# A change to a kernel

A Trainium2 kernel in Tile for eight cores. Each change is traced through the code before it is run; then its result is given, and at the end why.

## The inputs

From the reference program:

~~~python
D_MODEL = 1024
BATCH = 1
SEQ = 1024
DEPTH = 1
HEAD_DIM = 64
FOX_HEADS = 8
FOX_WIDTH = FOX_HEADS * HEAD_DIM
DIFF_HEADS = 4
DIFF_QK_DIM = 64
DIFF_V_DIM = 2 * DIFF_QK_DIM
DIFF_WIDTH = DIFF_HEADS * DIFF_V_DIM
MIX_WIDTH = FOX_WIDTH + DIFF_WIDTH
D_FF = ((8 * D_MODEL + 767) // 768) * 256
BLOCK_Q = 128
EPS = 1e-6
NEG_INF = -1e30
SPLIT_SIZES = (
    FOX_WIDTH,
    FOX_WIDTH,
    FOX_WIDTH,
    FOX_HEADS,
    2 * DIFF_HEADS * DIFF_QK_DIM,
    2 * DIFF_HEADS * DIFF_QK_DIM,
    DIFF_WIDTH,
)
IN_WIDTH = sum(SPLIT_SIZES)
MIX_WIDTH_2 = D_MODEL
POOL_WIDTH = MIX_WIDTH_2 // 2
POOL_WINDOWS = (2, 4, 8, 16)
N_POOL_GROUPS = len(POOL_WINDOWS)
POOL_GROUP = POOL_WIDTH // N_POOL_GROUPS
NA_WIDTH = MIX_WIDTH_2 - POOL_WIDTH
NA_HEAD_DIM = 64
NA_HEADS = NA_WIDTH // NA_HEAD_DIM
GRID_W = 64
WIN_ROWS = 8
WIN_COLS = 16
COL_BLOCK = 16
COL_BAND = 2 * WIN_COLS
N_COL_BLOCKS = GRID_W // COL_BLOCK
D_FF_2 = 4 * D_MODEL
IN_WIDTH_2 = POOL_WIDTH + 3 * NA_WIDTH
def setup_float32(seed=0):
    out = dict(first_inputs(seed))
    for name, value in second_inputs(seed + 1).items():
        if name != "x":
            out[name + "_2"] = value
    return out
def setup_float32(seed=0):
    import zlib
    import numpy as np
    out = dict(_drawn_inputs(seed))
    spreads = {}
    factors = {'lambda_k1': 3.017,
     'lambda_q2': 3.182,
     'diff_norm_g': 4.685,
     'ffn_norm_g': 4.048,
     'norm_mix_g_2': 4.786,
     'norm_mlp_g_2': 3.349,
     'final_g_2': 2.875}
    for name, (base, spread) in spreads.items():
        noise = np.random.default_rng([zlib.crc32(name.encode()), seed]).standard_normal(out[name].shape)
        drawn = base * np.exp(spread * noise) if base else spread * noise
        out[name] = __import__('jax').numpy.asarray(drawn.astype(out[name].dtype))
    for name, factor in factors.items():
        out[name] = (out[name] * factor).astype(out[name].dtype)
    return out
def setup_inputs():
    return {k: jnp.asarray(v).astype(jnp.bfloat16) for k, v in setup_float32(0).items()}
~~~

## The kernel

This version passes the check below.

~~~python
import concourse.bass as bass
from concourse import mybir
from concourse.kernels.custom_comms.mesh import tile_mesh_allgather_device, tile_mesh_alltoall_device
F32 = mybir.dt.float32
BF = mybir.dt.bfloat16
FH = mybir.dt.float16
AF = mybir.ActivationFunctionType
ALU = mybir.AluOpType
AX = mybir.AxisListType
G = [list(range(8))]
C8 = ("core_a", "core_b", "hbm")
EPS = 1e-6
NEG = -1e30
def input_shard_spec():
    return {
        "b_forget": (None, C8),
        "w_gate": (None, None, C8),
        "w_up": (None, None, C8),
        "w_down": (None, C8, None),
        "rpb_2": (None, C8, None, None),
        "w_up_2": (None, None, C8),
        "w_down_2": (None, C8, None),
    }
def kernel(tc, ins, outs):
    nc = tc.nc
    with (
        tc.sbuf_pool(name="cst", bufs=1) as cst,
        tc.sbuf_pool(name="wts", bufs=1) as wts,
        tc.sbuf_pool(name="big", bufs=1) as big,
        tc.sbuf_pool(name="wk", bufs=3) as wk,
        tc.psum_pool(name="ps", bufs=6) as psp,
        tc.psum_pool(name="tp", bufs=2) as tpp,
        tc.tile_pool(name="dr", bufs=1, space=bass.MemoryType.DRAM) as drp,
    ):
        _body(tc, nc, ins, outs, cst, wts, big, wk, psp, tpp, drp)
def _body(tc, nc, ins, outs, cst, wts, big, wk, psp, tpp, drp):
    V, A, P, T, S = nc.vector, nc.scalar, nc.gpsimd, nc.tensor, nc.sync
    def ps():
        return psp.tile([128, 512], F32, name="ps")
    def tpb(dt=FH):
        return tpp.tile([128, 1024], dt, name="tp")
    def tpf():
        return tpp.tile([128, 512], F32, name="tp")
    late = []
    def after(b, a):
        tc.add_manual_dep(b.ins, a.ins.name, mybir.DependencyInfo(mybir.DependencyClass.NoSync, mybir.DependencyReason.DATA), reason="order")
        return b
    def chain(*xs_):
        for a, b in zip(xs_, xs_[1:]):
            after(b, a)
        return xs_[-1]
    A.preload_act_table_set("natural_log_exp_and_others")
    def col(name, ap, k):
        t_ = cst.tile([128, k], BF, name=name)
        (S if late else A).dma_start(out=t_[:], in_=ap.rearrange("(k p) -> p k", p=128))
        f_ = cst.tile([128, k], F32, name=name + "f")
        late.append(lambda: P.tensor_copy(f_[:], t_[:]))
        return f_
    def bcast(name, ap, n, eng=A):
        t_ = cst.tile([128, n], BF, name=name)
        eng.dma_start(out=t_[:], in_=ap.rearrange("(o n) -> o n", o=1).broadcast_to([128, n]))
        return t_
    x_d = ins["x"][0]
    xa = wts.tile([128, 8192], BF, name="xa")
    xs = [xa[:, t * 1024:(t + 1) * 1024] for t in range(8)]
    def load_x(ts_):
        for t in ts_:
            S.dma_start(out=xs[t], in_=x_d[t * 128:(t + 1) * 128, :])
    load_x(range(4))
    ident = cst.tile([128, 128], BF, name="ident")
    identh = cst.tile([128, 128], FH, name="identh")
    identf = cst.tile([128, 128], F32, name="identf")
    onesb = cst.tile([128, 128], BF, name="onesb")
    onesf = cst.tile([128, 128], F32, name="onesf")
    epst = cst.tile([128, 1], F32, name="epst")
    P.memset(onesb[:], 1.0)
    P.affine_select(out=ident[:], in_=onesb[:], pattern=[[1, 128]], compare_op=ALU.is_equal, fill=0.0, base=0, channel_multiplier=-1)
    P.memset(onesf[:], 1.0)
    P.memset(epst[:], EPS)
    eps2 = cst.tile([128, 1], F32, name="eps2")
    P.memset(eps2[:], EPS * EPS)
    P.affine_select(out=identf[:], in_=onesf[:], pattern=[[1, 128]], compare_op=ALU.is_equal, fill=0.0, base=0, channel_multiplier=-1)
    g_mix = col("g_mix", ins["mix_norm_g"][0], 8)
    sp = S.partition_id()
    w_in = ins["w_in"][0].rearrange("(k p) n -> p k n", p=128)
    W0 = wts.tile([128, 3072], BF, name="W0")
    WA0 = W0[:, 0:2048].rearrange("p (k n) -> p k n", k=8)
    for o, c in ((0, 0), (64, 1544), (128, 512), (192, 2056)):
        S.dma_start(out=WA0[:, :, o:o + 64], in_=w_in[:, :, bass.ds(sp * 64 + c, 64)])
    WF = wts.tile([128, 8, 64], BF, name="WF")
    WD = wts.tile([128, 8, 128], BF, name="WD")
    WL = wts.tile([128, 8, 1], BF, name="WL")
    S.dma_start(out=WD[:], in_=w_in[:, :, bass.ds((sp // 2) * 128 + 2568, 128)])
    S.dma_start(out=WF[:], in_=w_in[:, :, bass.ds(sp * 64 + 1024, 64)])
    S.dma_start(out=WL[:], in_=w_in[:, :, bass.ds(sp + 1536, 1)])
    load_x(range(4, 8))
    bfg = bcast("bfg", ins["b_forget"][0], 1, S)
    lams = [bcast(n, ins[n][0], 64, S) for n in ("lambda_q1", "lambda_k1", "lambda_q2", "lambda_k2")]
    WA = wts.tile([128, 8, 256], FH, name="WA")
    WV = wts.tile([128, 8, 193], FH, name="WV")
    late.pop()()
    late.append(lambda: None)
    P.tensor_copy(identh[:], ident[:])
    mhalf = cst.tile([128, 4], F32, name="mhalf")
    P.memset(mhalf[:], -0.5)
    trif = cst.tile([128, 128], F32, name="trif")
    P.affine_select(out=trif[:], in_=onesf[:], pattern=[[1, 128]], compare_op=ALU.is_ge, fill=0.0, base=0, channel_multiplier=-1)
    cmask = cst.tile([128, 128], BF, name="cmask")
    zb = cst.tile([128, 128], BF, name="zb")
    P.memset(zb[:], 0.0)
    P.affine_select(out=cmask[:], in_=zb[:], pattern=[[-1, 128]], compare_op=ALU.is_ge, fill=NEG, base=0, channel_multiplier=1)
    tab = cst.tile([128, 8, 2], F32, name="tab")
    for h in range(4):
        P.memset(tab[:, 2 * h:2 * h + 2, 0:1], 2.0 ** (-2.0 * (h + 1)))
        P.memset(tab[:, 2 * h:2 * h + 2, 1:2], float(2 ** h))
    vp = V.partition_id()
    my = cst.tile([128, 2], F32, name="my")
    V.tensor_copy(my[:], tab[:, bass.ds(vp, 1), :].rearrange("p a b -> p (a b)"))
    hT = big.tile([128, 8, 1024], BF, name="hT")
    junk = wk.tile([128, 1024], BF, name="junk", bufs=1)
    ss8 = cst.tile([128, 8], F32, name="ss8")
    r8 = cst.tile([128, 8], F32, name="r8")
    rb = big.tile([128, 1024], F32, name="rb")
    def rsq(a_, name):
        l = wk.tile([128, a_.shape[1]], F32, name=name + "l", bufs=2)
        r = wk.tile([128, a_.shape[1]], F32, name=name, bufs=2)
        A.activation(out=l[:], in_=a_, func=AF.Ln, bias=epst[:, 0:1])
        A.activation(out=r[:], in_=l[:], func=AF.Exp, scale=-0.5)
        return r
    def pow_half(a_, n, name):
        r = wk.tile([128, n], F32, name=name, bufs=4)
        P.tensor_tensor(out=r[:], in0=a_, in1=mhalf[:, 0:n], op=ALU.pow)
        return r
    dv = []
    def xpose(t):
        pt = tpb(BF)
        for k in range(8):
            T.transpose(pt[:, k * 128:(k + 1) * 128], xs[t][:, k * 128:(k + 1) * 128], ident[:])
        dv.append(V.tensor_copy(hT[:, :, t * 128:(t + 1) * 128], pt[:].rearrange("p (k j) -> p k j", k=8)))
        A.activation(out=junk[:], in_=xs[t], func=AF.Square, scale=1.0 / 32, accum_out=ss8[:, t:t + 1])
    def rms(hf):
        c4 = slice(hf * 4, hf * 4 + 4)
        cs = slice(hf * 512, hf * 512 + 512)
        l = wk.tile([128, 4], F32, name="l8", bufs=2)
        A.activation(out=l[:], in_=ss8[:, c4], func=AF.Ln, bias=epst[:, 0:1])
        A.activation(out=r8[:, c4], in_=l[:], func=AF.Exp, scale=-0.5)
        pb = tpf()
        for j in range(4):
            t = hf * 4 + j
            T.matmul(pb[:, j * 128:(j + 1) * 128], lhsT=r8[:, t:t + 1].broadcast_to([128, 128]), rhs=identf[:], start=True, stop=True)
        A.copy(rb[:, cs], pb[:])
    qf = big.tile([128, 1024], FH, name="qf")
    kf = big.tile([128, 1024], FH, name="kf")
    qd = big.tile([128, 1024], FH, name="qd")
    kd = big.tile([128, 1024], FH, name="kd")
    vt = big.tile([128, 8, 194], FH, name="vt")
    z = big.tile([128, 8], F32, name="z")
    def proj_qk(hf):
        cs = slice(hf * 512, hf * 512 + 512)
        for wo, (a, b), sc in ((0, (qf, qd), 0.125), (128, (kf, kd), 1.0)):
            p_ = ps()
            for k in range(8):
                T.matmul(p_[:], lhsT=WA[:, k, wo:wo + 128], rhs=hT[:, k, cs], start=(k == 0), stop=(k == 7))
            V.scalar_tensor_tensor(out=b[64:128, cs], in0=p_[64:128, :], scalar=sc, in1=rb[64:128, cs], op0=ALU.mult, op1=ALU.mult)
            V.scalar_tensor_tensor(out=a[0:64, cs], in0=p_[0:64, :], scalar=sc, in1=rb[0:64, cs], op0=ALU.mult, op1=ALU.mult)
    def proj_v(hf):
        for t in range(4 * hf, 4 * hf + 4):
            p_ = ps()
            for k in range(8):
                T.matmul(p_[:, 0:193], lhsT=hT[:, k, t * 128:(t + 1) * 128], rhs=WV[:, k, :], start=(k == 0), stop=(k == 7))
            A.activation(out=vt[:, t, 1:193], in_=p_[:, 0:192], func=AF.Copy, scale=r8[:, t:t + 1])
            V.scalar_tensor_tensor(out=z[:, t:t + 1], in0=p_[:, 192:193], scalar=r8[:, t:t + 1], in1=bfg[:], op0=ALU.mult, op1=ALU.add)
    for t in range(4):
        xpose(t)
    for k in range(8):
        dv.append(V.tensor_scalar(WA[:, k, :], WA0[:, k, :], g_mix[:, k:k + 1], None, op0=ALU.mult))
    rms(0)
    proj_qk(0)
    for k in range(8):
        dv.append(V.tensor_scalar(WV[:, k, 64:192], WD[:, k, :], g_mix[:, k:k + 1], None, op0=ALU.mult))
    dv.append(V.tensor_tensor(out=WV[:, :, 0:64], in0=WF[:], in1=g_mix[:].unsqueeze(2).broadcast_to([128, 8, 64]), op=ALU.mult))
    dv.append(V.tensor_tensor(out=WV[:, :, 192:193], in0=WL[:], in1=g_mix[:].unsqueeze(2), op=ALU.mult))
    for t in range(4, 8):
        xpose(t)
    rms(1)
    chain(*dv)
    P.memset(qd[0:64, :], 0.0)
    P.memset(qd[0:8, :], 64.0)
    P.memset(kd[0:64, :], 0.0)
    P.memset(vt[:, :, 0:1], 1.0)
    P.memset(vt[:, :, 193:194], 1.0)
    proj_v(0)
    Wo = wts.tile([128, 8, 1024], BF, name="Wo")
    S.dma_start(out=Wo[:], in_=ins["w_out"][0].rearrange("(k p) n -> p k n", p=128))
    Wgu = wts.tile([128, 16 * 352], BF, name="Wgu")
    Wg = Wgu[:, 0:2816].rearrange("p (k n) -> p k n", k=8)
    Wu = Wgu[:, 2816:5632].rearrange("p (k n) -> p k n", k=8)
    S.dma_start(out=Wg, in_=ins["w_gate"][0].rearrange("(k p) n -> p k n", p=128))
    S.dma_start(out=Wu, in_=ins["w_up"][0].rearrange("(k p) n -> p k n", p=128))
    FT = (128, 128, 96)
    Wd = wts.tile([128, 3, 1024], BF, name="Wd")
    for i, n in enumerate(FT):
        S.dma_start(out=Wd[0:n, i, :], in_=ins["w_down"][0][i * 128:i * 128 + n, :])
    w_in2 = ins["w_in_2"][0].rearrange("(k p) n -> p k n", p=128)
    W2 = wts.tile([128, 8, 256], BF, name="W2")
    for o, c in ((0, 512), (64, 1024), (128, 1536), (192, 0)):
        S.dma_start(out=W2[:, :, o:o + 64], in_=w_in2[:, :, bass.ds(sp * 64 + c, 64)])
    Wo2 = wts.tile([128, 8, 1024], BF, name="Wo2")
    S.dma_start(out=Wo2[:], in_=ins["w_out_2"][0].rearrange("(k p) n -> p k n", p=128))
    Wp = wts.tile([128, 4, 128], BF, name="Wp")
    S.dma_start(out=Wp[:], in_=ins["w_pool_2"][0].rearrange("g c d -> c g d"))
    Wu2 = wts.tile([128, 8, 512], BF, name="Wu2")
    S.dma_start(out=Wu2[:], in_=ins["w_up_2"][0].rearrange("(k p) n -> p k n", p=128))
    Wd2 = wts.tile([128, 4, 1024], BF, name="Wd2")
    S.dma_start(out=Wd2[:], in_=ins["w_down_2"][0].rearrange("(k p) n -> p k n", p=128))
    g_ffn = col("g_ffn", ins["ffn_norm_g"][0], 8)
    g_dif = col("g_dif", ins["diff_norm_g"][0], 1)
    g_mix2 = col("g_mix2", ins["norm_mix_g_2"][0], 8)
    g_mlp2 = col("g_mlp2", ins["norm_mlp_g_2"][0], 8)
    psc = col("psc", ins["pool_scale_2"][0], 4)
    g_fin = col("g_fin", ins["final_norm_g"], 8)
    gfin2 = bcast("gfin2", ins["final_g_2"], 1024, S)
    gd8 = cst.tile([128, 1], F32, name="gd8")
    ggm = cst.tile([128, 8], F32, name="ggm")
    late.append(lambda: P.tensor_tensor(out=ggm[:], in0=g_fin[:], in1=g_mix2[:], op=ALU.mult))
    gsq = cst.tile([128, 8, 128], BF, name="gsq")
    gs8 = cst.tile([128, 8], F32, name="gs8")
    late.append(lambda: P.tensor_tensor(out=gs8[:], in0=g_fin[:], in1=g_fin[:], op=ALU.mult))
    late.append(lambda: P.tensor_copy(gsq[:], gs8[:].unsqueeze(2).broadcast_to([128, 8, 128])))
    late.append(lambda: P.tensor_scalar(gd8[:], g_dif[:], 0.8, None, op0=ALU.mult))
    e12 = cst.tile([128, 2], F32, name="e12")
    for i in range(2):
        V.scalar_tensor_tensor(out=junk[:, 0:64], in0=lams[2 * i][:], scalar=1.0, in1=lams[2 * i + 1][:], op0=ALU.mult, op1=ALU.mult, accum_out=e12[:, i:i + 1])
    A.activation(out=e12[:], in_=e12[:], func=AF.Exp)
    nlam = cst.tile([128, 1], F32, name="nlam")
    V.tensor_tensor(out=nlam[:], in0=e12[:, 1:2], in1=e12[:, 0:1], op=ALU.subtract)
    V.tensor_scalar(nlam[:], nlam[:], -0.2, None, op0=ALU.add)
    P.memset(qf[64:72, :], 64.0)
    Ekd = big.tile([128, 8, 8], FH, name="Ekd")
    P.memset(Ekd[:], 0.0)
    P.memset(Ekd[:, :, 3:5], 64.0)
    P.memset(Ekd[:, :, 5:7], -64.0)
    Ekf = big.tile([128, 8, 8], FH, name="Ekf")
    P.tensor_copy(Ekf[:], Ekd[:])
    Ekn = big.tile([128, 8, 8], FH, name="Ekn")
    P.tensor_copy(Ekn[:], Ekd[:])
    pos = cst.tile([128, 8, 2], F32, name="pos")
    P.iota(pos[:, :, 0], pattern=[[128, 8]], base=0, channel_multiplier=0, allow_small_or_imprecise_dtypes=True)
    P.iota(pos[:, :, 1], pattern=[[0, 8]], base=0, channel_multiplier=1, allow_small_or_imprecise_dtypes=True)
    V.tensor_scalar(Ekd[:, :, 0:2], pos[:], my[:, 0:1], 1.0 / 64, op0=ALU.mult, op1=ALU.mult)
    def k_extras(E, kT, lo):
        pt = tpb()
        for t in range(8):
            T.transpose(pt[lo:lo + 8, t * 128:(t + 1) * 128], E[:, t, :], identh[:])
        A.copy(kT[lo:lo + 8, :], pt[lo:lo + 8, :])
    k_extras(Ekd, kd, 0)
    def decay():
        az = wk.tile([128, 8], F32, name="az")
        V.scalar_tensor_tensor(out=az[:], in0=z[:], scalar=-1.0, in1=z[:], op0=ALU.mult, op1=ALU.max)
        A.activation(out=az[:], in_=az[:], func=AF.Exp, scale=-1.0)
        A.activation(out=az[:], in_=az[:], func=AF.Ln, bias=1.0)
        lf = wk.tile([128, 8], F32, name="lf")
        V.scalar_tensor_tensor(out=lf[:], in0=z[:], scalar=0.0, in1=az[:], op0=ALU.min, op1=ALU.subtract)
        inc = wk.tile([128, 8], F32, name="inc")
        V.tensor_tensor_scan(out=inc[:], data0=onesf[:, 0:8], data1=lf[:], initial=0.0, op0=ALU.mult, op1=ALU.add)
        V.tensor_tensor(out=inc[:], in0=inc[:], in1=lf[:], op=ALU.subtract)
        pc = tpf()
        T.matmul(pc[:, 0:8], lhsT=trif[:], rhs=lf[:], start=True, stop=False)
        T.matmul(pc[:, 0:8], lhsT=onesf[:], rhs=inc[:], start=False, stop=True)
        r1 = wk.tile([128, 8], F32, name="r1")
        V.tensor_scalar(r1[:], pc[:, 0:8], -1.0 / 64, None, op0=ALU.mult)
        V.tensor_copy(Ekf[:, :, 0], r1[:])
        V.tensor_tensor(out=r1[:], in0=r1[:], in1=Ekf[:, :, 0], op=ALU.subtract)
        V.tensor_copy(Ekf[:, :, 1], r1[:])
        V.tensor_tensor(out=r1[:], in0=r1[:], in1=Ekf[:, :, 1], op=ALU.subtract)
        V.tensor_copy(Ekf[:, :, 2], r1[:])
        k_extras(Ekf, kf, 64)
    class Unit:
        def __init__(self, t, kts, qT, kT, rows, lo, Eq, bias_qk, bias_kq, vap, dv, lcol, out_ap):
            self.__dict__.update(locals())
            self.qs = slice(t * 128, (t + 1) * 128)
            self.ch = [kts[i:i + 4] for i in range(0, len(kts), 4)]
        def scores(self):
            nm = wk.tile([128, 1], F32, name="nm", bufs=4)
            mx = wk.tile([128, 2], F32, name="mx", bufs=4) if len(self.ch) > 1 else None
            for ci, c in enumerate(self.ch):
                p_ = ps()
                w = len(c) * 128
                b = self.bias_qk(c)
                T.matmul(p_[:, 0:w], lhsT=self.qT[self.rows, self.qs], rhs=self.kT[self.rows, c[0] * 128:c[0] * 128 + w], start=True, stop=(b is None))
                if b is not None:
                    off, bap, wid = b
                    T.matmul(p_[:, off:off + wid], lhsT=ident[:], rhs=bap, start=False, stop=True)
                if mx is None:
                    V.tensor_reduce(out=nm[:], in_=p_[:, 0:w], axis=AX.X, op=ALU.max, negate=True)
                else:
                    V.tensor_reduce(out=mx[:, ci:ci + 1], in_=p_[:, 0:w], axis=AX.X, op=ALU.max)
            if mx is not None:
                V.tensor_reduce(out=nm[:], in_=mx[:], axis=AX.X, op=ALU.max, negate=True)
            E = self.Eq[:, self.t, :]
            P.tensor_copy(E[:, 3:4], nm[:])
            self.anchor = P.tensor_tensor(out=E[:, 4:5], in0=nm[:], in1=E[:, 3:4], op=ALU.subtract).ins
        def maxima(self):
            lo = self.lo
            pt = tpb(BF)
            T.transpose(pt[lo:lo + 8, 0:128], self.Eq[:, self.t, :], ident[:])
            V.tensor_scalar(self.qT[lo:lo + 8, self.qs], pt[lo:lo + 8, 0:128], 1.0 / 64, None, op0=ALU.mult)
        def probs(self):
            self.PT = wk.tile([128, 1024], FH, name="PT", bufs=3)
            for ci, c in enumerate(self.ch):
                p_ = ps()
                for j, kt in enumerate(c):
                    b = self.bias_kq(kt)
                    o_ = p_[:, j * 128:(j + 1) * 128]
                    T.matmul(o_, lhsT=self.kT[self.rows, kt * 128:(kt + 1) * 128], rhs=self.qT[self.rows, self.qs], start=True, stop=(b is None))
                    if b is not None:
                        T.matmul(o_, lhsT=b, rhs=ident[:], start=False, stop=True)
                w = len(c) * 128
                A.activation(out=self.PT[:, ci * 512:ci * 512 + w], in_=p_[:, 0:w], func=AF.Exp)
        def values(self):
            po = tpf()
            n = len(self.kts)
            dv = self.dv
            for i, kt in enumerate(self.kts):
                T.matmul(po[:, 0:dv + 1], lhsT=self.PT[:, i * 128:(i + 1) * 128], rhs=self.vap(kt), start=(i == 0), stop=(i == n - 1))
            rl = wk.tile([128, 1], F32, name="rl", bufs=4)
            V.reciprocal(rl[:], po[:, self.lcol:self.lcol + 1])
            o0 = 1 if self.lcol == 0 else 0
            A.activation(out=self.out_ap, in_=po[:, o0:o0 + dv], func=AF.Copy, scale=rl[:, 0:1])
    def attend(units, hooks):
        n = len(units)
        for i in range(n + 5):
            for f in hooks.get(i, ()):
                f()
            if i < n:
                units[i].scores()
            if 0 <= i - 2 < n:
                units[i - 2].maxima()
            if 0 <= i - 3 < n:
                units[i - 3].probs()
            if 0 <= i - 4 < n:
                units[i - 4].values()
    def new_Eq(name):
        Eq = big.tile([128, 8, 8], BF, name=name)
        P.memset(Eq[:], 0.0)
        P.memset(Eq[:, :, 0:3], 4096.0)
        return Eq
    def causal_qk(t):
        return lambda c: ((t - c[0]) * 128, cmask[:], 128) if c[-1] == t else None
    def causal_kq(t):
        return lambda kt: cmask[:] if kt == t else None
    def tables():
        zf = cst.tile([64, 19 * 96], BF, name="zf")
        P.memset(zf[:], 0.0)
        Qd = drp.tile([64 * 19 * 96], BF, name="Qd")
        qt = Qd[:]
        S.dma_start(out=qt.rearrange("(q f) -> q f", q=64), in_=zf[:])
        rp = ins["rpb_2"][0][0]
        S.dma_start(
            out=bass.AP(tensor=qt.tensor, offset=qt.offset + 2 * 96 + 1, ap=[[19 * 96 + 1, 64], [96, 15], [1, 31]]),
            in_=rp.unsqueeze(0).broadcast_to([64, 15, 31]),
        )
        TB = cst.tile([128, 18, 64], BF, name="TB")
        q3 = qt.rearrange("(q s f) -> q s f", q=64, f=96)
        for i in range(2):
            S.dma_start(out=TB[i * 64:(i + 1) * 64, :, :], in_=q3[:, 1 - i:19 - i, 16:80])
        c0 = cst.tile([128, 1], F32, name="c0")
        for i in range(2):
            P.iota(c0[i * 64:(i + 1) * 64, :], pattern=[[0, 1]], base=-8, channel_multiplier=1, allow_small_or_imprecise_dtypes=True)
        P.tensor_scalar(c0[:], c0[:], 0.0, 48.0, op0=ALU.max, op1=ALU.min)
        kc = cst.tile([128, 64], F32, name="kc")
        P.iota(kc[:], pattern=[[1, 64]], base=0, channel_multiplier=0, allow_small_or_imprecise_dtypes=True)
        P.tensor_scalar(kc[:], kc[:], c0[:, 0:1], None, op0=ALU.subtract)
        ok = cst.tile([128, 64], F32, name="ok")
        P.tensor_scalar(ok[:], kc[:], 0.0, None, op0=ALU.is_ge)
        P.tensor_scalar(kc[:], kc[:], 15.0, None, op0=ALU.is_le)
        P.tensor_tensor(out=ok[:], in0=ok[:], in1=kc[:], op=ALU.mult)
        ng = cst.tile([128, 64], F32, name="ng")
        P.tensor_scalar(ng[:], ok[:], 1.0, -NEG, op0=ALU.subtract, op1=ALU.mult)
        P.tensor_tensor(out=TB[:], in0=TB[:], in1=ok[:].unsqueeze(1).broadcast_to([128, 18, 64]), op=ALU.mult)
        P.tensor_tensor(out=TB[:], in0=TB[:], in1=ng[:].unsqueeze(1).broadcast_to([128, 18, 64]), op=ALU.add)
        rm = cst.tile([128, 18], F32, name="rm")
        P.memset(rm[:], NEG)
        for i in range(2):
            P.memset(rm[i * 64:(i + 1) * 64, 4 + i:12 + i], 0.0)
        TI = cst.tile([128, 18, 64], BF, name="TI")
        P.tensor_tensor(out=TI[:], in0=TB[:], in1=rm[:].unsqueeze(2).broadcast_to([128, 18, 64]), op=ALU.add)
        dd = cst.tile([128, 3, 128], F32, name="dd")
        P.iota(dd[:], pattern=[[128, 3], [-1, 128]], base=-128, channel_multiplier=1, allow_small_or_imprecise_dtypes=True)
        nh_ = cst.tile([128, 2], F32, name="nh_")
        P.tensor_scalar(nh_[:, 0:1], my[:, 1:2], -1.0, None, op0=ALU.mult)
        b1 = cst.tile([128, 3, 128], F32, name="b1")
        P.tensor_scalar(b1[:], dd[:], nh_[:, 0:1], None, op0=ALU.is_ge)
        P.tensor_scalar(dd[:], dd[:], my[:, 1:2], None, op0=ALU.is_lt)
        BM = cst.tile([128, 3, 128], BF, name="BM")
        P.tensor_tensor(out=BM[:], in0=b1[:], in1=dd[:], op=ALU.mult)
        tk = cst.tile([128, 8], F32, name="tk")
        P.iota(tk[:], pattern=[[128, 8]], base=0, channel_multiplier=1, allow_small_or_imprecise_dtypes=True)
        th = cst.tile([128, 8], F32, name="th")
        P.tensor_scalar(th[:], tk[:], my[:, 1:2], 1024.0, op0=ALU.add, op1=ALU.min)
        P.tensor_scalar(tk[:], tk[:], my[:, 1:2], 0.0, op0=ALU.subtract, op1=ALU.max)
        rc = cst.tile([128, 8], F32, name="rc")
        V.tensor_tensor(out=rc[:], in0=th[:], in1=tk[:], op=ALU.subtract)
        V.reciprocal(rc[:], rc[:])
        qn = big.tile([128, 1024], FH, name="qn")
        kn = big.tile([128, 1024], FH, name="kn")
        P.memset(qn[64:72, :], 64.0)
        vu = big.tile([128, 8, 129], FH, name="vu")
        P.memset(vu[:, :, 0:1], 1.0)
        Eqn = new_Eq("Eqn")
        return zf, TB, TI, BM, rc, qn, kn, vu, Eqn
    sD = big.tile([128, 8, 128], FH, name="sD")
    sF = big.tile([128, 8, 64], FH, name="sF")
    Eqd, Eqf = new_Eq("Eqd"), new_Eq("Eqf")
    rD = big.tile([128, 8, 128], FH, name="rD")
    rF = big.tile([128, 8, 64], FH, name="rF")
    units = [Unit(t, list(range(t + 1)), qd, kd, slice(0, 128), 0, Eqd, causal_qk(t), causal_kq(t), lambda kt: vt[:, kt, 65:194], 128, 128, sD[:, t, :]) for t in range(8)]
    units += [Unit(t, list(range(t + 1)), qf, kf, slice(0, 72), 64, Eqf, causal_qk(t), causal_kq(t), lambda kt: vt[:, kt, 0:65], 64, 0, sF[:, t, :]) for t in range(8)]
    df = big.tile([128, 4, 128], F32, name="df")
    dn = big.tile([128, 4, 128], FH, name="dn")
    mT = big.tile([128, 8, 128], FH, name="mT")
    x1T = rb[:].rearrange("p (k j) -> p k j", k=8)
    x2 = big.tile([128, 1024], F32, name="x2")
    x2T = x2[:].rearrange("p (k j) -> p k j", k=8)
    y = big.tile([128, 1024], F32, name="y")
    yT = y[:].rearrange("p (k j) -> p k j", k=8)
    own = big.tile([128, 4, 256], FH, name="own")
    on1 = cst.tile([128, 128], BF, name="on1")
    late.append(lambda: P.memset(on1[:], 1.0))
    def heads_T(r_, k0):
        pt = tpb()
        f_ = r_.rearrange("p a b -> p (a b)")
        for i in range(4):
            T.transpose(pt[:, i * 128:(i + 1) * 128], f_[:, i * 128:(i + 1) * 128], identh[:])
        o_ = mT[:, k0:k0 + 4, :].rearrange("p a b -> p (a b)")
        A.copy(o_[:, 0:256], pt[:, 0:256])
        V.tensor_copy(o_[:, 256:512], pt[:, 256:512])
    def out_proj(W, ks, base, out, tail=None):
        for hh in range(2):
            p_ = ps()
            for f in range(4):
                ft = hh * 4 + f
                for i, k in enumerate(ks):
                    T.matmul(p_[:, f * 128:(f + 1) * 128], lhsT=W[:, k, ft * 128:(ft + 1) * 128], rhs=mT[:, k, :], start=(i == 0), stop=(i == 3))
            V.tensor_tensor(out=out[:, hh * 4:hh * 4 + 4, :], in0=p_[:].rearrange("p (a b) -> p a b", a=4), in1=base(hh), op=ALU.add)
            if tail is not None:
                tail(hh * 4, 4)
    def sq_sum(xT, accs):
        def go(f0, nf):
            sq = wk.tile([128, 512], BF, name="sq", bufs=2)
            A.activation(out=sq[:, 0:nf * 128], in_=xT[:, f0:f0 + nf, :].rearrange("p a b -> p (a b)"), func=AF.Square)
            for w, acc in accs:
                for f in range(nf):
                    T.matmul(acc[:, 0:128], lhsT=w(f0 + f), rhs=sq[:, f * 128:(f + 1) * 128], start=(f0 + f == 0), stop=(f0 + f == 7))
        return go
    def rs_b(acc, bias, name):
        l = wk.tile([128, 128], F32, name="rsl", bufs=1)
        r = wk.tile([128, 128], F32, name=name, bufs=1)
        A.activation(out=l[:], in_=acc, func=AF.Ln, scale=1.0 / 1024, bias=bias)
        A.activation(out=r[:], in_=l[:], func=AF.Exp, scale=-0.5)
        return r
    def gather(xT, r, g, parts):
        for k in range(8):
            V.scalar_tensor_tensor(out=own[:, k // 2, (k % 2) * 128:(k % 2) * 128 + 128], in0=xT[:, k, :], scalar=g[:, k:k + 1], in1=r[:], op0=ALU.mult, op1=ALU.mult)
        with tc.collective(replica_groups=G, shared_outs=list(parts), sems=4) as cc:
            for i in range(4):
                inc = cc.remote_dma_broadcast_einops(parts[i], own[:, i, :], remote_sem=cc.sems[i], repeat="R p f -> S p R f")
            for i in range(4):
                cc.wait_inc(cc.sems[i], inc, acquire=[parts[i]])
    def diff_a():
        rD4 = rD[:].rearrange("p (h c) d -> p h c d", c=2)
        V.scalar_tensor_tensor(out=df[:], in0=rD4[:, :, 1, :], scalar=nlam[:, 0:1], in1=rD4[:, :, 0, :], op0=ALU.mult, op1=ALU.add)
        ss4 = wk.tile([128, 4], F32, name="ss4", bufs=1)
        for h in range(4):
            A.activation(out=junk[:, 0:128], in_=df[:, h, :], func=AF.Square, scale=128 ** -0.5, accum_out=ss4[:, h:h + 1])
        r4 = rsq(ss4[:], "r4")
        V.tensor_tensor(out=dn[:], in0=df[:], in1=r4[:].unsqueeze(2).broadcast_to([128, 4, 128]), op=ALU.mult)
    def diff_b():
        pt = tpb()
        for i in range(4):
            T.transpose(pt[:, i * 128:(i + 1) * 128], dn[:, i, :], identh[:])
        V.tensor_scalar(mT[:, 4:8, :].rearrange("p a b -> p (a b)"), pt[:, 0:512], gd8[:, 0:1], None, op0=ALU.mult)
        out_proj(Wo, (4, 5, 6, 7), lambda hh: hT[:, hh * 4:hh * 4 + 4, bass.ds(vp * 128, 128)], x2T)
    def lates():
        with tc.issue_after(units[4].anchor):
            for f in late:
                f()
    attend(units, {
        3: [lambda: proj_qk(1)],
        4: [lambda: proj_v(1)],
        5: [decay],
        6: [lates],
        12: [lambda: tile_mesh_alltoall_device(tc, rD[:], sD[:], replica_groups=G)],
        15: [diff_a],
        17: [diff_b],
    })
    tile_mesh_alltoall_device(tc, rF[:], sF[:], replica_groups=G)
    heads_T(rF[:], 0)
    acc = tpf()
    out_proj(Wo, (0, 1, 2, 3), lambda hh: x2T[:, hh * 4:hh * 4 + 4, :], x1T, sq_sum(x1T, [(lambda f: on1[:], acc)]))
    hTf = hT[:].rearrange("p a b -> p (a b)")
    ag = [hTf.bitcast(FH)[:, i * 2048:(i + 1) * 2048].rearrange("p (a b) -> p a b", a=8) for i in range(4)]
    r = rs_b(acc[:, 0:128], epst[:, 0:1], "rT")
    tc.keep_in_program_order(A.preload_act_table_set("silu_and_others"))
    gather(x1T, r, g_ffn, ag)
    dum = cst.tile([128, 1], F32, name="dum")
    anchor = P.tensor_copy(dum[:], own[:, 3, 255:256]).ins
    def sumsq(x_, s_):
        A.activation(out=junk[:, 0:x_.shape[1]], in_=x_, func=AF.Square, scale=1.0 / 32, accum_out=s_)
    def plus(s_, n, name):
        a_ = wk.tile([128, 1], F32, name=name, bufs=4)
        V.tensor_reduce(out=a_[:], in_=s_, axis=AX.X, op=ALU.add)
        return a_
    def hrhs(parts, k, hf):
        return parts[k // 2][:, hf * 4:hf * 4 + 4, (k % 2) * 128:(k % 2) * 128 + 128]
    def htok(parts, k, t):
        return parts[k // 2][:, t, (k % 2) * 128:(k % 2) * 128 + 128]
    aT = W0[:, 0:3072].bitcast(FH).rearrange("p (i n) -> p i n", i=3)
    for hf in range(2):
        cs = slice(hf * 512, hf * 512 + 512)
        acc = []
        for i, n in enumerate(FT):
            acc.append((i, n, Wg, ps()))
            acc.append((i, n, Wu, ps()))
        for kk in range(4) if hf == 0 else range(1):
            for i, n, W, p_ in acc:
                for k in range(kk * 2, kk * 2 + 2) if hf == 0 else range(8):
                    T.matmul(p_[0:n, :], lhsT=W[:, k, i * 128:i * 128 + n], rhs=hrhs(ag, k, hf), start=(k == 0), stop=(k == 7))
        for i, n in enumerate(FT):
            sg = wk.tile([128, 512], FH, name="sg")
            A.activation(out=sg[0:n, :], in_=acc[2 * i][3][0:n, :], func=AF.Silu)
            V.tensor_tensor(out=aT[0:n, i, cs], in0=acc[2 * i + 1][3][0:n, :], in1=sg[0:n, :], op=ALU.mult)
    CH = ((0, 512), (512, 256), (768, 256))
    def chunks(ap):
        return [ap[:, 8 * o:8 * (o + n)].rearrange("p (a b) -> p a b", a=8) for o, n in CH]
    CHF = ((0, 4), (4, 2), (6, 2))
    def down_T(sends, recvs, go):
        with tc.collective(replica_groups=G, shared_outs=list(recvs), sems=3) as cc:
            for c, (f0, nf) in enumerate(CHF):
                for hf in range(2):
                    for f in range(nf):
                        p_ = ps()
                        for i, n in enumerate(FT):
                            T.matmul(p_[:], lhsT=Wd[0:n, i, (f0 + f) * 128:(f0 + f + 1) * 128], rhs=aT[0:n, i, hf * 512:hf * 512 + 512], start=(i == 0), stop=(i == 2))
                        (V.tensor_copy if f % 2 else A.copy)(sends[c][:, hf * 4:hf * 4 + 4, f * 128:(f + 1) * 128], p_[:].rearrange("p (s j) -> p s j", s=4))
                inc = cc.remote_dma_broadcast_einops(recvs[c], sends[c], remote_sem=cc.sems[c], rearrange="R p S f -> S p R f")
            for c in range(3):
                cc.wait_inc(cc.sems[c], inc, acquire=[recvs[c]])
        for c, (f0, nf) in enumerate(CHF):
            n_ = nf * 128
            p_ = ps()
            for r_ in range(8):
                T.matmul(p_[:, 0:n_], lhsT=identh[:], rhs=recvs[c][:, r_, :], start=(r_ == 0), stop=(r_ == 7))
            V.tensor_tensor(out=x2T[:, f0:f0 + nf, :], in0=p_[:, 0:n_].rearrange("p (a b) -> p a b", b=128), in1=x1T[:, f0:f0 + nf, :], op=ALU.add)
            go(f0, nf)
    def down_reduce(aT_, W, kts, sends, recvs, idt, resid, x_out, s_, gb, xg, sg_):
        with tc.collective(replica_groups=G, shared_outs=list(recvs), sems=3) as cc:
            for c, (o, n_) in enumerate(CH):
                for t in range(8):
                    p_ = ps()
                    for i, n in enumerate(kts):
                        T.matmul(p_[:, 0:n_], lhsT=aT_[0:n, i, t * 128:(t + 1) * 128], rhs=W[0:n, i, o:o + n_], start=(i == 0), stop=(i == len(kts) - 1))
                    (V.tensor_copy if t % 2 else A.copy)(sends[c][:, t, :], p_[:, 0:n_])
                inc = cc.remote_dma_broadcast_einops(recvs[c], sends[c], remote_sem=cc.sems[c], rearrange="R p S f -> S p R f")
            for c in range(3):
                cc.wait_inc(cc.sems[c], inc, acquire=[recvs[c]])
        for c, (o, n_) in enumerate(CH):
            cs = slice(o, o + n_)
            p_ = ps()
            for r_ in range(8):
                T.matmul(p_[:, 0:n_], lhsT=idt[:], rhs=recvs[c][:, r_, :], start=(r_ == 0), stop=(r_ == 7))
            V.tensor_tensor(out=x_out[:, cs], in0=p_[:, 0:n_], in1=resid[:, cs], op=ALU.add)
            sumsq(x_out[:, cs], s_[:, c:c + 1])
            V.tensor_tensor(out=xg[:, cs], in0=x_out[:, cs], in1=gb[:, cs], op=ALU.mult)
            if sg_ is not None:
                sumsq(xg[:, cs], sg_[:, c:c + 1])
    tc.keep_in_program_order(A.preload_act_table_set("natural_log_exp_and_others"))
    snd_h = chunks(Wo[:].rearrange("p a b -> p (a b)").bitcast(FH))
    rcv_h = chunks(xa[:].bitcast(FH))
    a1, ag1 = tpf(), tpf()
    down_T(snd_h, rcv_h, sq_sum(x2T, [(lambda f: gsq[:, f, :], ag1), (lambda f: on1[:], a1)]))
    m1 = wk.tile([128, 128], F32, name="m1", bufs=1)
    V.tensor_copy(m1[:], a1[:, 0:128])
    u = wk.tile([128, 128], F32, name="u", bufs=1)
    V.scalar_tensor_tensor(out=u[:], in0=m1[:], scalar=EPS, in1=ag1[:, 0:128], op0=ALU.mult, op1=ALU.add)
    r12 = rs_b(u[:], eps2[:, 0:1], "rT")
    gather(x2T, r12, ggm, ag)
    r1 = rs_b(m1[:], epst[:, 0:1], "r1T")
    for k in range(8):
        V.scalar_tensor_tensor(out=yT[:, k, :], in0=x2T[:, k, :], scalar=g_fin[:, k:k + 1], in1=r1[:], op0=ALU.mult, op1=ALU.mult)
    with tc.issue_after(anchor):
        zf, TB, TI, BM, rc, qn, kn, vu, Eqn = tables()
    k_extras(Ekn, kn, 64)
    for hf in range(2):
        cs = slice(hf * 512, hf * 512 + 512)
        p_ = ps()
        for k in range(8):
            T.matmul(p_[:], lhsT=W2[:, k, 0:128], rhs=hrhs(ag, k, hf), start=(k == 0), stop=(k == 7))
        V.tensor_scalar(qn[0:64, cs], p_[0:64, :], 0.125, None, op0=ALU.mult)
        A.copy(kn[0:64, cs], p_[64:128, :])
        for t in range(4 * hf, 4 * hf + 4):
            p_ = ps()
            for k in range(8):
                T.matmul(p_[:, 0:128], lhsT=htok(ag, k, t), rhs=W2[:, k, 128:256], start=(k == 0), stop=(k == 7))
            (V.tensor_copy if t % 2 else A.copy)(vu[:, t, 1:129], p_[:, 0:128])
    sP = big.tile([128, 8, 64], FH, name="sP")
    for t in range(8):
        p_ = tpf()
        js = [j for j in (-1, 0, 1) if 0 <= t + j < 8]
        for i, j in enumerate(js):
            T.matmul(p_[:, 0:64], lhsT=BM[:, j + 1, :], rhs=vu[:, t + j, 65:129], start=(i == 0), stop=(i == len(js) - 1))
        V.scalar_tensor_tensor(out=sP[:, t, :], in0=p_[:, 0:64], scalar=rc[:, t:t + 1], in1=vu[:, t, 65:129], op0=ALU.mult, op1=ALU.subtract)
    rP = big.tile([128, 8, 64], FH, name="rP")
    tile_mesh_alltoall_device(tc, rP[:], sP[:], replica_groups=G)
    def pool_out():
        pt = tpb()
        rP2 = rP[:].rearrange("p a b -> p (a b)")
        for i in range(4):
            T.transpose(pt[:, i * 128:(i + 1) * 128], rP2[:, i * 128:(i + 1) * 128], identh[:])
        A.copy(pT[:].rearrange("p a b -> p (a b)"), pt[:, 0:512])
        p_ = ps()
        for i in range(4):
            T.matmul(p_[:, i * 128:(i + 1) * 128], lhsT=Wp[:, i, :], rhs=pT[:, i, :], start=True, stop=True)
        V.tensor_tensor(out=mT[:, 0:4, :], in0=p_[:].rearrange("p (a b) -> p a b", a=4), in1=psc[:].unsqueeze(2).broadcast_to([128, 4, 128]), op=ALU.mult)
        out_proj(Wo2, (0, 1, 2, 3), lambda hh: yT[:, hh * 4:hh * 4 + 4, :], yT)
    pT = big.tile([128, 4, 128], FH, name="pT")
    sN = big.tile([128, 8, 64], FH, name="sN")
    nu = []
    KT = [(0, 4), (0, 4), (0, 5), (1, 6), (2, 7), (3, 8), (4, 8), (4, 8)]
    for t in range(8):
        tb = (TI if 2 <= t <= 5 else TB)[:].rearrange("p s f -> p (s f)")
        def bqk(c, t=t, tb=tb):
            s0 = (2 * (c[0] - t) + 8) * 64
            return 0, tb[:, s0:s0 + 128 * len(c)], 128 * len(c)
        def bkq(kt, t=t, tb=tb):
            s0 = (2 * (kt - t) + 8) * 64
            return tb[:, s0:s0 + 128]
        nu.append(Unit(t, list(range(*KT[t])), qn, kn, slice(0, 72), 64, Eqn, bqk, bkq, lambda kt: vu[:, kt, 0:65], 64, 0, sN[:, t, :]))
    attend(nu, {6: [pool_out]})
    rN = big.tile([128, 8, 64], FH, name="rN")
    tile_mesh_alltoall_device(tc, rN[:], sN[:], replica_groups=G)
    heads_T(rN[:], 4)
    acc = tpf()
    x3T = x1T
    out_proj(Wo2, (4, 5, 6, 7), lambda hh: yT[:, hh * 4:hh * 4 + 4, :], x3T, sq_sum(x3T, [(lambda f: on1[:], acc)]))
    r = rs_b(acc[:, 0:128], epst[:, 0:1], "rT")
    gather(x3T, r, g_mlp2, ag)
    aT2 = Wgu[:, 0:4096].rearrange("p (i n) -> p i n", i=4)
    for hf in range(2):
        cs = slice(hf * 512, hf * 512 + 512)
        acc = [ps() for _ in range(4)]
        for kk in range(4) if hf == 0 else range(1):
            for i in range(4):
                for k in range(kk * 2, kk * 2 + 2) if hf == 0 else range(8):
                    T.matmul(acc[i][:], lhsT=Wu2[:, k, i * 128:(i + 1) * 128], rhs=hrhs(ag, k, hf), start=(k == 0), stop=(k == 7))
        for i in range(4):
            rl = wk.tile([128, 512], BF, name="sg")
            A.activation(out=rl[:], in_=acc[i][:], func=AF.Relu)
            V.tensor_tensor(out=aT2[:, i, cs], in0=acc[i][:], in1=rl[:], op=ALU.mult)
    for hh in range(2):
        pt = tpf()
        for f in range(4):
            T.transpose(pt[:, f * 128:(f + 1) * 128], x3T[:, hh * 4 + f, :], identf[:])
        A.copy(x2[:, hh * 512:hh * 512 + 512], pt[:])
    x3, x4 = x2, rb
    snd_b = chunks(Wo[:].rearrange("p a b -> p (a b)"))
    rcv_b = chunks(xa[:])
    s3 = wk.tile([128, 3], F32, name="s3", bufs=4)
    down_reduce(aT2, Wd2, (128,) * 4, snd_b, rcv_b, ident, x3, x4, s3, gfin2, y, None)
    r = rsq(plus(s3[:], 3, "a1")[:], "rn")
    of = big.tile([128, 2, 512], BF, name="of")
    V.tensor_scalar(of[:, 0, :], y[:, 0:512], r[:, 0:1], None, op0=ALU.mult)
    A.activation(out=of[:, 1, :], in_=y[:, 512:1024], func=AF.Copy, scale=r[:, 0:1])
    Wo2f = Wo2[:].rearrange("p a b -> p (a b)")
    ob = [Wo2f[:, i * 4096:(i + 1) * 4096].rearrange("p (a b) -> p a b", a=8) for i in range(2)]
    o_d = outs[0][0].rearrange("(r p) f -> p r f", p=128)
    with tc.collective(replica_groups=G, shared_outs=ob, sems=2) as cc:
        for i in range(2):
            inc = cc.remote_dma_broadcast_einops(ob[i], of[:, i, :], remote_sem=cc.sems[i], repeat="R p f -> S p R f")
        for i in range(2):
            cc.wait_inc(cc.sems[i], inc, acquire=[ob[i]])
    for i in range(2):
        S.dma_start(out=o_d[:, :, i * 512:i * 512 + 512], in_=ob[i])
~~~

## The check

Each version is built for the chip and then run in the instruction-level simulator with its race detector on. The run must end, and the outputs must be finite and agree with the reference within bounds. A version can fail by a data race, a semaphore race, a deadlock, NaN or inf, wrong values, a read of memory that it has not written, or a refusal by the build. The simulator fills memory that was never written with NaN and refuses most reads of bytes that still belong to an earlier tile. Tile gives a tile its slot at its first write; tiles of one tag take their slots in the order in which the code first writes them, while other ready work may be reordered; a deadlock over slots is found when the kernel is built. The race detector takes semaphore waits and drains, with what follows from them, as order. Queue order serves between TensorE's matmuls and transposes, except in the row-tile case below; on another engine it does not order a compute instruction's write after an earlier compute instruction's read, whatever the distance. It also counts as data races, when nothing orders them, two engines on one PSUM bank and 32-partition quadrant, reads included; two matmuls from different row tiles of one tiling mode into one bank and quadrant; and two Pool instructions in which different Q7 cores both read or both write the same 16 partitions, the cores being counted from each operand's start partition. A wait on an engine's compute instruction covers its earlier compute instructions. Most reads of SBUF or PSUM bytes last written under another tensor's name are refused, padding included.

## Change 1, to the kernel above

~~~diff
--- before.py
+++ after.py
@@ -34,7 +34,26 @@
     ):
         _body(tc, nc, ins, outs, cst, wts, big, wk, psp, tpp, drp)
 def _body(tc, nc, ins, outs, cst, wts, big, wk, psp, tpp, drp):
-    V, A, P, T, S = nc.vector, nc.scalar, nc.gpsimd, nc.tensor, nc.sync
+    def after(b, a):
+        tc.add_manual_dep(b.ins, a.ins.name, mybir.DependencyInfo(mybir.DependencyClass.NoSync, mybir.DependencyReason.DATA), reason="order")
+        return b
+    def chain(*xs_):
+        for a, b in zip(xs_, xs_[1:]):
+            after(b, a)
+        return xs_[-1]
+    class InOrder:
+        def __init__(self, eng):
+            self.eng, self.last = eng, None
+        def __getattr__(self, name):
+            f = getattr(self.eng, name)
+            def g(*a, **k):
+                r = f(*a, **k)
+                if self.last is not None:
+                    after(r, self.last)
+                self.last = r
+                return r
+            return g
+    V, A, P, T, S = nc.vector, nc.scalar, nc.gpsimd, InOrder(nc.tensor), nc.sync
     def ps():
         return psp.tile([128, 512], F32, name="ps")
     def tpb(dt=FH):
@@ -42,13 +61,6 @@
     def tpf():
         return tpp.tile([128, 512], F32, name="tp")
     late = []
-    def after(b, a):
-        tc.add_manual_dep(b.ins, a.ins.name, mybir.DependencyInfo(mybir.DependencyClass.NoSync, mybir.DependencyReason.DATA), reason="order")
-        return b
-    def chain(*xs_):
-        for a, b in zip(xs_, xs_[1:]):
-            after(b, a)
-        return xs_[-1]
     A.preload_act_table_set("natural_log_exp_and_others")
     def col(name, ap, k):
         t_ = cst.tile([128, k], BF, name=name)
@@ -131,38 +143,63 @@
         r = wk.tile([128, n], F32, name=name, bufs=4)
         P.tensor_tensor(out=r[:], in0=a_, in1=mhalf[:, 0:n], op=ALU.pow)
         return r
-    dv = []
+    dv, ac = [], []
     def xpose(t):
         pt = tpb(BF)
         for k in range(8):
             T.transpose(pt[:, k * 128:(k + 1) * 128], xs[t][:, k * 128:(k + 1) * 128], ident[:])
-        dv.append(V.tensor_copy(hT[:, :, t * 128:(t + 1) * 128], pt[:].rearrange("p (k j) -> p k j", k=8)))
-        A.activation(out=junk[:], in_=xs[t], func=AF.Square, scale=1.0 / 32, accum_out=ss8[:, t:t + 1])
+        o_, i_ = hT[:, :, t * 128:(t + 1) * 128], pt[:].rearrange("p (k j) -> p k j", k=8)
+        if t in (4, 6):
+            ac.append(A.copy(o_, i_))
+        else:
+            dv.append(V.tensor_copy(o_, i_))
+        sq_(t)
+    def sq_(t):
+        ac.append(A.activation(out=junk[:], in_=xs[t], func=AF.Square, scale=1.0 / 32, accum_out=ss8[:, t:t + 1]))
     def rms(hf):
         c4 = slice(hf * 4, hf * 4 + 4)
         cs = slice(hf * 512, hf * 512 + 512)
         l = wk.tile([128, 4], F32, name="l8", bufs=2)
-        A.activation(out=l[:], in_=ss8[:, c4], func=AF.Ln, bias=epst[:, 0:1])
-        A.activation(out=r8[:, c4], in_=l[:], func=AF.Exp, scale=-0.5)
+        ac.append(A.activation(out=l[:], in_=ss8[:, c4], func=AF.Ln, bias=epst[:, 0:1]))
+        ac.append(A.activation(out=r8[:, c4], in_=l[:], func=AF.Exp, scale=-0.5))
         pb = tpf()
         for j in range(4):
             t = hf * 4 + j
             T.matmul(pb[:, j * 128:(j + 1) * 128], lhsT=r8[:, t:t + 1].broadcast_to([128, 128]), rhs=identf[:], start=True, stop=True)
-        A.copy(rb[:, cs], pb[:])
+        ac.append(A.copy(rb[:, cs], pb[:]))
     qf = big.tile([128, 1024], FH, name="qf")
     kf = big.tile([128, 1024], FH, name="kf")
     qd = big.tile([128, 1024], FH, name="qd")
     kd = big.tile([128, 1024], FH, name="kd")
     vt = big.tile([128, 8, 194], FH, name="vt")
     z = big.tile([128, 8], F32, name="z")
+    Ekd = big.tile([128, 8, 8], FH, name="Ekd")
+    P.memset(Ekd[:], 0.0)
+    P.memset(Ekd[:, :, 3:5], 64.0)
+    P.memset(Ekd[:, :, 5:7], -64.0)
+    Ekf = big.tile([128, 8, 8], FH, name="Ekf")
+    P.tensor_copy(Ekf[:], Ekd[:])
+    Ekn = big.tile([128, 8, 8], FH, name="Ekn")
+    P.tensor_copy(Ekn[:], Ekd[:])
+    pos = cst.tile([128, 8, 2], F32, name="pos")
+    P.iota(pos[:, :, 0], pattern=[[128, 8]], base=0, channel_multiplier=0, allow_small_or_imprecise_dtypes=True)
+    P.iota(pos[:, :, 1], pattern=[[0, 8]], base=0, channel_multiplier=1, allow_small_or_imprecise_dtypes=True)
+    V.tensor_scalar(Ekd[:, :, 0:2], pos[:], my[:, 0:1], 1.0 / 64, op0=ALU.mult, op1=ALU.mult)
+    def k_extras(E, kT, lo):
+        pt = tpb()
+        for t in range(8):
+            T.transpose(pt[lo:lo + 8, t * 128:(t + 1) * 128], E[:, t, :], identh[:])
+        A.copy(kT[lo:lo + 8, :], pt[lo:lo + 8, :])
     def proj_qk(hf):
         cs = slice(hf * 512, hf * 512 + 512)
         for wo, (a, b), sc in ((0, (qf, qd), 0.125), (128, (kf, kd), 1.0)):
             p_ = ps()
             for k in range(8):
                 T.matmul(p_[:], lhsT=WA[:, k, wo:wo + 128], rhs=hT[:, k, cs], start=(k == 0), stop=(k == 7))
-            V.scalar_tensor_tensor(out=b[64:128, cs], in0=p_[64:128, :], scalar=sc, in1=rb[64:128, cs], op0=ALU.mult, op1=ALU.mult)
-            V.scalar_tensor_tensor(out=a[0:64, cs], in0=p_[0:64, :], scalar=sc, in1=rb[0:64, cs], op0=ALU.mult, op1=ALU.mult)
+            for o_, lo in ((b, 64), (a, 0)):
+                v_ = V.scalar_tensor_tensor(out=o_[lo:lo + 64, cs], in0=p_[lo:lo + 64, :], scalar=sc, in1=rb[lo:lo + 64, cs], op0=ALU.mult, op1=ALU.mult)
+                if hf == 0:
+                    dv.append(v_)
     def proj_v(hf):
         for t in range(4 * hf, 4 * hf + 4):
             p_ = ps()
@@ -170,25 +207,28 @@
                 T.matmul(p_[:, 0:193], lhsT=hT[:, k, t * 128:(t + 1) * 128], rhs=WV[:, k, :], start=(k == 0), stop=(k == 7))
             A.activation(out=vt[:, t, 1:193], in_=p_[:, 0:192], func=AF.Copy, scale=r8[:, t:t + 1])
             V.scalar_tensor_tensor(out=z[:, t:t + 1], in0=p_[:, 192:193], scalar=r8[:, t:t + 1], in1=bfg[:], op0=ALU.mult, op1=ALU.add)
+    P.memset(kd[0:64, :], 0.0)
     for t in range(4):
         xpose(t)
+    k_extras(Ekd, kd, 0)
     for k in range(8):
         dv.append(V.tensor_scalar(WA[:, k, :], WA0[:, k, :], g_mix[:, k:k + 1], None, op0=ALU.mult))
     rms(0)
-    proj_qk(0)
     for k in range(8):
         dv.append(V.tensor_scalar(WV[:, k, 64:192], WD[:, k, :], g_mix[:, k:k + 1], None, op0=ALU.mult))
     dv.append(V.tensor_tensor(out=WV[:, :, 0:64], in0=WF[:], in1=g_mix[:].unsqueeze(2).broadcast_to([128, 8, 64]), op=ALU.mult))
     dv.append(V.tensor_tensor(out=WV[:, :, 192:193], in0=WL[:], in1=g_mix[:].unsqueeze(2), op=ALU.mult))
+    proj_qk(0)
+    P.memset(qd[0:64, :], 0.0)
+    P.memset(qd[0:8, :], 64.0)
+    P.memset(vt[:, :, 0:1], 1.0)
+    P.memset(vt[:, :, 193:194], 1.0)
+    P.memset(qf[64:72, :], 64.0)
     for t in range(4, 8):
         xpose(t)
     rms(1)
     chain(*dv)
-    P.memset(qd[0:64, :], 0.0)
-    P.memset(qd[0:8, :], 64.0)
-    P.memset(kd[0:64, :], 0.0)
-    P.memset(vt[:, :, 0:1], 1.0)
-    P.memset(vt[:, :, 193:194], 1.0)
+    chain(*ac)
     proj_v(0)
     Wo = wts.tile([128, 8, 1024], BF, name="Wo")
     S.dma_start(out=Wo[:], in_=ins["w_out"][0].rearrange("(k p) n -> p k n", p=128))
@@ -235,25 +275,6 @@
     nlam = cst.tile([128, 1], F32, name="nlam")
     V.tensor_tensor(out=nlam[:], in0=e12[:, 1:2], in1=e12[:, 0:1], op=ALU.subtract)
     V.tensor_scalar(nlam[:], nlam[:], -0.2, None, op0=ALU.add)
-    P.memset(qf[64:72, :], 64.0)
-    Ekd = big.tile([128, 8, 8], FH, name="Ekd")
-    P.memset(Ekd[:], 0.0)
-    P.memset(Ekd[:, :, 3:5], 64.0)
-    P.memset(Ekd[:, :, 5:7], -64.0)
-    Ekf = big.tile([128, 8, 8], FH, name="Ekf")
-    P.tensor_copy(Ekf[:], Ekd[:])
-    Ekn = big.tile([128, 8, 8], FH, name="Ekn")
-    P.tensor_copy(Ekn[:], Ekd[:])
-    pos = cst.tile([128, 8, 2], F32, name="pos")
-    P.iota(pos[:, :, 0], pattern=[[128, 8]], base=0, channel_multiplier=0, allow_small_or_imprecise_dtypes=True)
-    P.iota(pos[:, :, 1], pattern=[[0, 8]], base=0, channel_multiplier=1, allow_small_or_imprecise_dtypes=True)
-    V.tensor_scalar(Ekd[:, :, 0:2], pos[:], my[:, 0:1], 1.0 / 64, op0=ALU.mult, op1=ALU.mult)
-    def k_extras(E, kT, lo):
-        pt = tpb()
-        for t in range(8):
-            T.transpose(pt[lo:lo + 8, t * 128:(t + 1) * 128], E[:, t, :], identh[:])
-        A.copy(kT[lo:lo + 8, :], pt[lo:lo + 8, :])
-    k_extras(Ekd, kd, 0)
     def decay():
         az = wk.tile([128, 8], F32, name="az")
         V.scalar_tensor_tensor(out=az[:], in0=z[:], scalar=-1.0, in1=z[:], op0=ALU.mult, op1=ALU.max)
@@ -264,6 +285,9 @@
         inc = wk.tile([128, 8], F32, name="inc")
         V.tensor_tensor_scan(out=inc[:], data0=onesf[:, 0:8], data1=lf[:], initial=0.0, op0=ALU.mult, op1=ALU.add)
         V.tensor_tensor(out=inc[:], in0=inc[:], in1=lf[:], op=ALU.subtract)
+        dec.append((lf, inc))
+    def decay2():
+        lf, inc = dec[0]
         pc = tpf()
         T.matmul(pc[:, 0:8], lhsT=trif[:], rhs=lf[:], start=True, stop=False)
         T.matmul(pc[:, 0:8], lhsT=onesf[:], rhs=inc[:], start=False, stop=True)
@@ -274,7 +298,7 @@
         V.tensor_copy(Ekf[:, :, 1], r1[:])
         V.tensor_tensor(out=r1[:], in0=r1[:], in1=Ekf[:, :, 1], op=ALU.subtract)
         V.tensor_copy(Ekf[:, :, 2], r1[:])
-        k_extras(Ekf, kf, 64)
+    dec = []
     class Unit:
         def __init__(self, t, kts, qT, kT, rows, lo, Eq, bias_qk, bias_kq, vap, dv, lcol, out_ap):
             self.__dict__.update(locals())
@@ -304,7 +328,7 @@
             lo = self.lo
             pt = tpb(BF)
             T.transpose(pt[lo:lo + 8, 0:128], self.Eq[:, self.t, :], ident[:])
-            V.tensor_scalar(self.qT[lo:lo + 8, self.qs], pt[lo:lo + 8, 0:128], 1.0 / 64, None, op0=ALU.mult)
+            self.i_max = V.tensor_scalar(self.qT[lo:lo + 8, self.qs], pt[lo:lo + 8, 0:128], 1.0 / 64, None, op0=ALU.mult).ins
         def probs(self):
             self.PT = wk.tile([128, 1024], FH, name="PT", bufs=3)
             for ci, c in enumerate(self.ch):
@@ -316,7 +340,7 @@
                     if b is not None:
                         T.matmul(o_, lhsT=b, rhs=ident[:], start=False, stop=True)
                 w = len(c) * 128
-                A.activation(out=self.PT[:, ci * 512:ci * 512 + w], in_=p_[:, 0:w], func=AF.Exp)
+                self.i_exp = A.activation(out=self.PT[:, ci * 512:ci * 512 + w], in_=p_[:, 0:w], func=AF.Exp).ins
         def values(self):
             po = tpf()
             n = len(self.kts)
@@ -459,7 +483,12 @@
         A.activation(out=l[:], in_=acc, func=AF.Ln, scale=1.0 / 1024, bias=bias)
         A.activation(out=r[:], in_=l[:], func=AF.Exp, scale=-0.5)
         return r
+    def warm(n):
+        p_ = ps()
+        for _ in range(n):
+            T.matmul(p_[:], lhsT=identh[:], rhs=qf[:, 0:512], start=True, stop=True)
     def gather(xT, r, g, parts):
+        warm(8)
         for k in range(8):
             V.scalar_tensor_tensor(out=own[:, k // 2, (k % 2) * 128:(k % 2) * 128 + 128], in0=xT[:, k, :], scalar=g[:, k:k + 1], in1=r[:], op0=ALU.mult, op1=ALU.mult)
         with tc.collective(replica_groups=G, shared_outs=list(parts), sems=4) as cc:
@@ -489,12 +518,15 @@
         3: [lambda: proj_qk(1)],
         4: [lambda: proj_v(1)],
         5: [decay],
+        7: [decay2],
+        8: [lambda: k_extras(Ekf, kf, 64)],
         6: [lates],
         12: [lambda: tile_mesh_alltoall_device(tc, rD[:], sD[:], replica_groups=G)],
-        15: [diff_a],
-        17: [diff_b],
     })
     tile_mesh_alltoall_device(tc, rF[:], sF[:], replica_groups=G)
+    with tc.issue_after(units[15].i_max), tc.issue_after(units[15].i_exp):
+        diff_a()
+    diff_b()
     heads_T(rF[:], 0)
     acc = tpf()
     out_proj(Wo, (0, 1, 2, 3), lambda hh: x2T[:, hh * 4:hh * 4 + 4, :], x1T, sq_sum(x1T, [(lambda f: on1[:], acc)]))
@@ -636,9 +668,11 @@
             s0 = (2 * (kt - t) + 8) * 64
             return tb[:, s0:s0 + 128]
         nu.append(Unit(t, list(range(*KT[t])), qn, kn, slice(0, 72), 64, Eqn, bqk, bkq, lambda kt: vu[:, kt, 0:65], 64, 0, sN[:, t, :]))
-    attend(nu, {6: [pool_out]})
+    attend(nu, {})
     rN = big.tile([128, 8, 64], FH, name="rN")
     tile_mesh_alltoall_device(tc, rN[:], sN[:], replica_groups=G)
+    with tc.issue_after(nu[7].i_max), tc.issue_after(nu[7].i_exp):
+        pool_out()
     heads_T(rN[:], 4)
     acc = tpf()
     x3T = x1T
~~~

### Trace

1. Hunks in order.
 - `after`/`chain` move up. `InOrder` wraps `nc.tensor`, so each TensorE instruction gets a NoSync edge to the previous one.
 - `xpose`: hT copies of t=4 and t=6 go to ScalarE. Squares, Ln, Exp and the rb copies are collected in `ac`.
 - Ekd, Ekf, Ekn, pos and `k_extras` move before `proj_qk`. `k_extras(Ekd, kd, 0)` runs after the first four xposes, using tag "tp".
 - `proj_qk` is rewritten as a loop over (b,64),(a,0). For hf=0 its writes join `dv`. `proj_qk(0)` moves after the WV scaling.
 - Memsets of kd, qd, vt and qf[64:72] move. `chain(*ac)` is added.
 - `decay` is split into `decay`, `decay2` and a `k_extras(Ekf, kf, 64)` hook, at i=5, 7 and 8.
 - `i_max` and `i_exp` are recorded on units.
 - `warm(n)` is new: a "ps" tile and n matmuls reading identh and qf[:, 0:512]. `gather` calls `warm(8)`.
 - diff_a and diff_b move behind the second all-to-all, and `pool_out` moves behind the third, under `issue_after`.

2. `InOrder`: does strict TensorE order close a cycle over "tp" (2 slots)? Of T's work, every release depends only on earlier T work.

3. Can the V or A chains run against that order? `dv` is copies 0–3, WA×8, WV×8, WF, WL, four proj_qk(0) evacuations, copies 5 and 7. The evacuations need proj_qk(0) and rb's first half. rb needs `ac`: squares 0–3, Ln, Exp, copy. None needs xpose5. `ac` then has copy 4, square 4, square 5, copy 6, square 6, square 7, Ln, Exp, copy, and copy 4 needs xpose4, which waits only on k_extras. No back edge appears.

4. Moved Ekd block: who writes its inputs first? `P.memset(Ekd...)`, `pos` from iota, `my` from V earlier, `identh` from P earlier. Ekf and Ekn copy Ekd before columns 0:2 are overwritten, as the text order demands. `k_extras` writes kd[0:8] after `P.memset(kd[0:64, :], 0.0)`, which precedes it in the text, so the tracked WAW keeps zeros from erasing the extras. The later kd[64:128] writes are on other partitions.

5. `qd[0:64]` zero then `qd[0:8]` 64: both Pool operands start at partition 0, so the core assignment matches. qf[64:72] is written before the first `maxima` overwrites those rows. vt edge columns are set before any value matmul. These moves lose nothing.

6. Decay split: `dec = []` is executed before `attend` calls `decay`. At i=5 `dec.append((lf, inc))`; at i=7 `decay2` reads `dec[0]`; at i=8 the hook transposes Ekf before `units[8].scores()` reads kf rows 0:72, since hooks run first. "lf" and "inc" have 3 slots and are allocated once, so they are not recycled.

7. Delayed diff: x2T is written in diff_b, then read as base in `out_proj(... x1T ...)`. mT[4:8] is written by diff_b and mT[0:4] by heads_T, each before its readers. diff_b reads hT before `gather` fills `ag`, which views hT. The `issue_after` edges point to instructions of unit 15, made earlier. No cycle arises. x1T views rb, whose readers in proj_qk are done.

8. `pool_out` after the rN all-to-all: T order puts its transposes after all nu units. It writes mT[0:4] and adds into yT before the next out_proj reads yT. rP was received earlier; pT, psc and Wp are defined. Ps slots there are one at a time.

9. `warm(8)`: `T.matmul(p_[:], lhsT=identh[:], rhs=qf[:, 0:512], start=True, stop=True)`. Shapes: identh 128×128 fp16, rhs 128×512 fp16, out 512 fp32, one bank: legal. Is the slot returned? The tile has no reader, so its accessors are just the eight matmuls. The following 6-slot FFN accumulators come after it, so the slot is free by then.

10. Are all 128 partitions of qf written? List every writer of qf. `proj_qk` writes `o_[lo:lo + 64, cs]` with (a, 0), so qf[0:64] for hf 0 and 1. `P.memset(qf[64:72, :], 64.0)` gives rows 64–71. `maxima` writes `qT[lo:lo + 8, qs]` with lo=64, rows 64–71 again, for t=0 to 7. `k_extras` targets kd, kf and kn, never qf. No writer reaches rows 72–127.

11. Did earlier readers need those rows? The F units use `slice(0, 72)`, so they contract only rows 0–71. qd is complete (0:64 memset, 64:128 projected), but `warm` names qf, not qd. Therefore 56 partitions × 512 columns are read with no write under that name. qf belongs to "big", bufs=1, allocated once, so no earlier tile of its own tag could have filled them.

12. Does the unread result excuse it? The operand read itself occurs when the first `gather(x1T, ...)` runs. A matmul computes `lhsT.T @ rhs` over the contraction partitions (the Trainium skill, TensorE: Matmul & The Clock Gate), so rows 72–127 enter the sum. Those outputs have no consumer, and the next user of the bank starts with `start=True`, so final values would not be spoiled; the fault is the read of unwritten bytes.

13. Weighing: the T chain, slots, moved blocks and split decay close. The read of qf[72:128] is on every schedule, on every core, at the first of three gathers. The forecast is a stop for a read of memory never written.

Verdict before the run: it reads memory that it has not written, or goes out of bounds (chance of passing: 8 in 100).

### Result

The version read memory that it had not written, or went out of bounds.

~~~text
concourse.bass_interp.WorkerFailure: Worker process crashed during simulation: 1 (exit code 1), 2 (exit code 1), 3 (exit code 1), 4 (exit code 1), 5 (exit code 1), 6 (exit code 1), 7 (exit code 1), 8 (exit code 1)
Worker 1 raised RuntimeError: Attempt to read data for sbuf tensor qf_195 (id: 38) accessed memory that's partially uninitialized
(The other workers' errors are in this exception's `raised`, and on stderr.)
~~~

## Trying a fix

Steps 10 to 12 found it: the message's `qf_195` is the tile that `warm` reads over all 128 partitions, of which rows 72 to 127 have no writer. The repair needs a wholly written operand; `qd` is one and keeps the matmuls' full shape.

~~~diff
--- before.py
+++ after.py
@@ -487,5 +487,5 @@
         p_ = ps()
         for _ in range(n):
-            T.matmul(p_[:], lhsT=identh[:], rhs=qf[:, 0:512], start=True, stop=True)
+            T.matmul(p_[:], lhsT=identh[:], rhs=qd[:, 0:512], start=True, stop=True)
     def gather(xT, r, g, parts):
         warm(8)
~~~

Shape, dtype and slot count stay the same. The trace found none there, so a pass is likely. Chance of passing: 86 in 100.

The patched version passed the check.

The run confirms, in the simulator only since the patched version was not run on a chip, that the new operand is written throughout and that no further fault lay behind the stop. The patch cures the fault and keeps all eight matmuls per call at full shape, giving up no part of the change. Cutting `identh` and `qf` to rows 0 to 71 in `warm` would be another place to mend, so the repair did not need a wholly written operand, as the text before the run has it. No hunk was tested alone.

## Why change 1 failed

Before the change, `slice(0, 72)` in the attention units built on `qf` kept every read inside the written rows.

Only the simulator's check objects. On a chip the product of the stale bytes would land in a PSUM tile nobody reads, and the bank's next group begins with `start=True`, which by the Trainium skill's PSUM page clears the bits and overwrites. This was not run on a chip.

The trace in hindsight. The forecast was right. Steps 10 and 11 decided it. Step 1 is false in "`pool_out` moves behind the third": the all-to-alls go rD, rF, rP, rN, so rN's is the fourth. Its "under `issue_after`" holds for `diff_a` and `pool_out` only: `diff_b()` stands outside the `with`. Step 3 is false in "which waits only on k_extras": `InOrder` also puts xpose4 behind the 16 matmuls of `proj_qk(0)`, and it needs x tile 4 loaded; still no cycle follows. The result shows that the build found no slot deadlock. The patched version's pass supports the closures on the order chains, the split decay and the moved blocks in the simulator.

To carry over. When a change adds filler matmuls on an existing buffer, list that buffer's writers by partition and column, and compare them with the full extent of the new operand rather than with the slice that earlier readers used.
